# A change to a kernel

A Trainium2 kernel in Tile. Each change is traced through the code before it is run; then its result is given, and at the end why.

## The inputs

From the reference program:

~~~python
D_MODEL = 1024
BATCH = 1
SEQ = 2048
DEPTH = 1
D_MIX = D_MODEL
D_MLSTM = D_MIX // 2
D_POOL = D_MIX - D_MLSTM
N_MLSTM_HEADS = 4
HEAD_DIM = D_MLSTM // N_MLSTM_HEADS
POOL_WINDOWS = (2, 4, 8, 16)
N_POOL_GROUPS = len(POOL_WINDOWS)
POOL_GROUP_DIM = D_POOL // N_POOL_GROUPS
N_DIRS = 2
N_GATE_COLS = N_DIRS * 2 * N_MLSTM_HEADS
D_IN_PROJ = 4 * D_MLSTM + N_GATE_COLS + D_POOL
D_FF = 4 * D_MODEL
CHUNK = 128
EPS = 1e-6
kernel_name = "hybrid_mlstm_pool_adaln_encoder"
_drawn_inputs = setup_inputs
def setup_inputs(seed: int = 0) -> dict:
    key = jax.random.key(seed)
    ks = jax.random.split(key, 17)
    f32 = jnp.float32
    H = N_MLSTM_HEADS
    def nrm(k, shape, scale):
        return jax.random.normal(k, shape, f32) * scale
    x = nrm(ks[0], (BATCH, SEQ, D_MODEL), 1.0)
    c = nrm(ks[1], (BATCH, D_MODEL), 1.0)
    w_ada = nrm(ks[2], (DEPTH, D_MODEL, 6 * D_MODEL), D_MODEL ** -0.5)
    b_ada = nrm(ks[3], (DEPTH, 6 * D_MODEL), 0.02)
    g_mix = 1.0 + nrm(ks[4], (DEPTH, D_MODEL), 0.05)
    w_in = nrm(ks[5], (DEPTH, D_MODEL, D_IN_PROJ), D_MODEL ** -0.5)
    b_igate = nrm(ks[6], (DEPTH, N_DIRS, H), 0.1)
    b_fgate = (jnp.broadcast_to(jnp.linspace(3.0, 6.0, H, dtype=f32), (DEPTH, N_DIRS, H))
               + nrm(ks[7], (DEPTH, N_DIRS, H), 0.1))
    g_head = 1.0 + nrm(ks[8], (DEPTH, D_MLSTM), 0.05)
    w_pool = nrm(ks[9], (DEPTH, N_POOL_GROUPS, POOL_GROUP_DIM, POOL_GROUP_DIM), POOL_GROUP_DIM ** -0.5)
    pool_scale = 1.0 + nrm(ks[10], (DEPTH, D_POOL), 0.1)
    w_out = nrm(ks[11], (DEPTH, D_MIX, D_MODEL), D_MIX ** -0.5)
    g_ffn = 1.0 + nrm(ks[12], (DEPTH, D_MODEL), 0.05)
    w_ff1 = nrm(ks[13], (DEPTH, D_MODEL, D_FF), D_MODEL ** -0.5)
    w_ff2 = nrm(ks[14], (DEPTH, D_FF, D_MODEL), D_FF ** -0.5)
    g_final = 1.0 + nrm(ks[15], (D_MODEL,), 0.05)
    return {"x": x, "c": c, "w_ada": w_ada, "b_ada": b_ada, "g_mix": g_mix, "w_in": w_in,
            "b_igate": b_igate, "b_fgate": b_fgate, "g_head": g_head, "w_pool": w_pool,
            "pool_scale": pool_scale, "w_out": w_out, "g_ffn": g_ffn, "w_ff1": w_ff1,
            "w_ff2": w_ff2, "g_final": g_final}
def setup_inputs(seed=0):
    import zlib
    import numpy as np
    out = dict(_drawn_inputs(seed))
    spreads = {}
    factors = {'b_igate': 8.0, 'g_head': 5.602}
    for name, (base, spread) in spreads.items():
        noise = np.random.default_rng([zlib.crc32(name.encode()), seed]).standard_normal(out[name].shape)
        drawn = base * np.exp(spread * noise) if base else spread * noise
        out[name] = __import__('jax').numpy.asarray(drawn.astype(out[name].dtype))
    for name, factor in factors.items():
        out[name] = (out[name] * factor).astype(out[name].dtype)
    return out
~~~

## The kernel

This version passes the check below. Parts that the changes do not touch are left out, as marked.

~~~python
from contextlib import ExitStack
import concourse.bass as bass
import concourse.tile as tile
from concourse import mybir
from concourse.masks import make_identity
from concourse._compat import with_exitstack
F32 = mybir.dt.float32
F32R = mybir.dt.float32r
BF16 = mybir.dt.bfloat16
AF = mybir.ActivationFunctionType
ALU = mybir.AluOpType
PSUM = bass.MemoryType.PSUM
DRAM = bass.MemoryType.DRAM
P = 128
D = 1024
T = 2048
KT = D // P
NT = T // P
NB = T // 512
H = 4
# ... lines 21 to 27 left out
VG = 272
@with_exitstack
def block_kernel(ctx, tc, x, x_t, cb, w_ada, b_ada, g_mix, g_ffn, g_head, p_scale, w_col, w_vg,
                 w_v2, w_o, w_1, w_2, w_pool, b_gate, edge, g_fin, out):
    nc = tc.nc
    ve, sc, gp, pe, dma = nc.vector, nc.scalar, nc.gpsimd, nc.tensor, nc.sync.dma_start
    def asf(ap):
        return ap.bitcast(F32)
    dram = ctx.enter_context(tc.tile_pool(name="dram", bufs=1, space=DRAM))
    const = ctx.enter_context(tc.tile_pool(name="const", bufs=1))
    big = ctx.enter_context(tc.tile_pool(name="big", bufs=7))
    mix = ExitStack()
    wev = mix.enter_context(tc.tile_pool(name="wev", bufs=3))
    big8 = mix.enter_context(tc.tile_pool(name="big8", bufs=1))
    wq = mix.enter_context(tc.tile_pool(name="wq", bufs=2))
    wp = mix.enter_context(tc.tile_pool(name="wp", bufs=2))
    psA = mix.enter_context(tc.tile_pool(name="psA", bufs=2, space=PSUM))
    def raw(name, n=D):
        t = wp.tile([P, D], F32, tag="raw", name=name, bufs=3)
# ... lines 47 to 59 left out
    def small(name, src, n):
        t = const.tile([P, n], F32, name=name)
        dma(t, src)
        return t
    c_bc = wp.tile([P, D], F32, tag="bc", name="c_bc", bufs=1)
# ... lines 65 to 67 left out
    s1 = const.tile([P, KT], F32, name="s1")
    s2 = const.tile([P, KT], F32, name="s2")
    G2 = const.tile([P, 2, P], F32, name="G2")
    rstd2 = const.tile([P, NT], F32, name="rstd2")
    def late_consts():
        return (small("gffn", g_ffn, KT), small("ghead", g_head, H), small("pscale", p_scale, 4),
                small("bgate", b_gate, 2))
    dma_act = nc.scalar.dma_start
    qk_d = [[dram.tile([P, 2, 512], F32, name=f"qkd{h}_{b}") for b in range(NB)] for h in range(H)]
# ... lines 77 to 90 stand in the diff
    def mod_sum(j, w):
        ve.scalar_tensor_tensor(w, w, 1.0, c_bc, ALU.mult, ALU.mult, accum_out=mod[:, j:j + 1])
    def mod_col(j):
        w = raw(f"ada{j}")
        dma(w, w_ada[j])
        mod_sum(j, w)
        ve.tensor_tensor(mod[:, j:j + 1], mod[:, j:j + 1], bada[:, j:j + 1], ALU.add)
    def rstd_of(dst, ss, n):
        m = dst.shape[1]
        gp.tensor_scalar(dst, ss, 1.0 / n, EPS, ALU.mult, ALU.add)
        gp.tensor_tensor(dst, dst, mhalf[:, :m], ALU.pow)
    Hh, Hl = [None] * NB, [None] * NB
    with tc.tile_pool(name="pv", bufs=1) as pv, tc.tile_pool(name="psV", bufs=2, space=PSUM) as psV:
        ts = []
        for i in range(4):
            t = pv.tile([P, D], F32, tag="xt", name=f"xt{i}", bufs=4)
# ... lines 107 to 109 left out
        gmix = small("gmix", g_mix, KT)
        ada = []
        for k in range(0, KT, 2):
            w = big.tile([P, 4, D], F32, tag="big", name=f"ada_{k}")
# ... lines 114 to 116 left out
            if k == 0:
                vraw = big.tile([P, 4 * D], F32, tag="big", name="vraw")
                vgr = vraw[:, :KT * VG].rearrange("p (a n) -> p a n", a=KT)
                dma(vgr, w_vg)
            if k == 2:
                v2r = [vraw[:, KT * VG:KT * VG + D], raw("v2r")]
# ... lines 123 to 127 left out
        for n in range(2):
            q = slice(512 * n, 512 * n + 512)
            ps = tp(f"c{n}")
            pe.matmul(ps, ones[0:1, :], c_row[:, q], start=True, stop=True)
            sc.activation(sgc[:, q], ps, AF.Sigmoid)
            ve.tensor_tensor(c_bc[:, q], ps, sgc[:, q], ALU.mult)
        bsc = pv.tile([P, KT], F32, name="bsc")
        ve.tensor_scalar(bsc, bada[:, 8:16], 1.0, None, ALU.add)
        def stats(i, t):
            ss = rstd2[:, i:i + 1]
            junk = evt(f"jk{i}").bitcast(BF16)
            ins = sc.activation(junk[:, :D], t, AF.Square, accum_out=ss)
            if i == 0:
                tc.keep_in_program_order(ins)
            rstd_of(ss, ss, D)
# ... lines 143 to 149 stand in the diff
                i = 4 * b + j
                t = raw(f"xs{i}")
                dma(t, x[i * P:(i + 1) * P, :])
                ve.tensor_scalar(dg[:, j], ident, stats(i, t), None, ALU.mult)
            h_tiles(b)
            xk = []
            for q in range(4):
                t = pv.tile([P, 2, 512], F32, tag="xt", name=f"xk{b}_{q}", bufs=4)
# ... lines 158 to 165 left out
        def split_k(b, k, src):
            hf = pv.tile([P, 512], F32, tag="hf", name=f"hf{b}_{k}", bufs=2)
            sc.activation(hf, src, AF.Identity, bias=mod[:, k:k + 1], scale=s1[:, k:k + 1])
            sc.copy(Hh[b][:, k, :], hf)
            ve.tensor_tensor(Hl[b][:, k, :], hf, asf(Hh[b][:, k, :]), ALU.subtract)
# ... lines 171 to 176 left out
        def norm_later(b, rb, xk, k):
            ve.tensor_tensor(xk[k], xk[k], rb, ALU.mult)
            split_k(b, k, xk[k])
        vgh, vgl, v2h, v2l = [], [], [], []
        def vg_weights(p2):
            hh = pv.tile([P, 2, VG], F32R, name=f"vgh{p2}")
            hl = pv.tile([P, 2, VG], F32R, name=f"vgl{p2}")
            r = vgr[:, 2 * p2:2 * p2 + 2]
            tc.keep_in_program_order(sc.copy(hh, r))
            ve.tensor_tensor(hl, r, asf(hh), ALU.subtract)
            vgh.extend((hh[:, 0], hh[:, 1]))
            vgl.extend((hl[:, 0], hl[:, 1]))
        def v2_weights(p4):
            hh = wq.tile([P, 4, 256], F32R, tag="whi", name=f"v2h{p4}")
            hl = wq.tile([P, 4, 256], F32R, tag="wlo", name=f"v2l{p4}")
            tc.keep_in_program_order(sc.copy(hh, v2r[p4]))
            ve.tensor_tensor(hl, v2r[p4], asf(hh), ALU.subtract)
            v2h.extend(hh[:, a] for a in range(4))
            v2l.extend(hl[:, a] for a in range(4))
        vacc = {}
        def vg_mm(i, k):
# ... lines 198 to 206 left out
            hh, hl = Hh[b][:, k, j * P:(j + 1) * P], Hl[b][:, k, j * P:(j + 1) * P]
            st, en = k == 0, k == KT - 1
            pe.matmul(pa[:, :VG], hh, vgh[k], start=st, stop=False)
            pe.matmul(pb[:, :256], hh, v2h[k], start=st, stop=False)
            pe.matmul(pa[:, :VG], hh, vgl[k], start=False, stop=False)
            pe.matmul(pb[:, :256], hh, v2l[k], start=False, stop=False)
# ... lines 213 to 257 left out
    def gate_rows(pg):
# ... lines 259 to 261 left out
        ps = tp("gT")
# ... lines 263 to 267 left out
        sc.activation(t0, t0, AF.Exp, scale=-1.0)
        sc.activation(t0, t0, AF.Ln, bias=1.0)
# ... lines 270 to 281 left out
        ps = tp("gL")
        pe.transpose(ps[0:1, 0:P], lasts[:, 0:1], ident)
        pe.transpose(ps[0:1, P:2 * P], lasts[:, 1:2], ident)
        rows = pg.tile([1, 4, P], F32, name="g_rows")
# ... lines 286 to 298 left out
        ps = tp("gM")
# ... lines 300 to 313 left out
        sc.activation(a, u, AF.Exp, bias=mp)
# ... lines 315 to 317 left out
        sc.activation(wk, v, AF.Exp, bias=ul)
        sc.activation(m_, m_, AF.Exp, scale=-1.0)
# ... lines 320 to 322 left out
        ps = tp("gC")
# ... lines 324 to 332 left out
        ps = tp("gD")
        pe.matmul(ps[:, 0:P], ones, dd, start=True, stop=True)
        ve.tensor_copy(decb, ps[:, 0:P])
    def col_weights(ci):
        r = raw(f"wr{ci}").rearrange("p (k n) -> p k n", k=KT)
        dma(r, w_col[ci])
        hh = wq.tile([P, KT, P], F32R, tag="whi", name=f"wh{ci}")
        hl = wq.tile([P, KT, P], F32R, tag="wlo", name=f"wl{ci}")
        sc.copy(hh, r)
        ve.tensor_tensor(hl, r, asf(hh), ALU.subtract)
        return hh, hl
    def col_mm(ci, b, w):
        hh, hl = w
        ps = mm(f"c{ci}_{b}")
        for k in range(KT):
            pe.matmul(ps, hh[:, k], Hh[b][:, k], start=k == 0, stop=False)
            pe.matmul(ps, hh[:, k], Hl[b][:, k], start=False, stop=False)
            pe.matmul(ps, hl[:, k], Hh[b][:, k], start=False, stop=k == KT - 1)
            if k in (2, 5, 7):
                yield
        return ps
    def mod_row(j0):
        return mod_d[j0:j0 + KT, :].rearrange("(o a) n -> o (a n)", o=1).broadcast_to([P, D])
    with tc.tile_pool(name="pu", bufs=2) as pu, tc.tile_pool(name="psU", bufs=2, space=PSUM) as psU:
        wpl = pu.tile([P, 4, P], F32, name="wpl", bufs=1)
        dma(wpl, w_pool)
        edgec = pu.tile([P, 64], F32, name="edgec", bufs=1)
        dma(edgec, edge)
        pgs = ExitStack()
        pg = pgs.enter_context(tc.tile_pool(name="pg", bufs=1))
        gates = gate_rows(pg)
        w = col_weights(15)
        for g in (3, 2, 1, 0):
            win = WIN[g]
            hw = win // 2
            u = pu.tile([P, T + 16], F32, tag="u", name=f"u{g}")
            gp.memset(u[:, 0:8], 0.0)
            gp.memset(u[:, T + 8:T + 16], 0.0)
            for b in range(NB):
# ... lines 372 to 380 left out
                sc.copy(u[:, 8 + 512 * b:8 + 512 * b + 512], ps)
# ... lines 382 to 384 left out
            s = pu.tile([P, T + 16], F32, tag="s", name=f"s{g}", bufs=1)
            n = T + 15
            ve.tensor_tensor(s[:, 0:n], u[:, 0:n], u[:, 1:n + 1], ALU.add)
            d = 2
            while d < win:
                n -= d
                ve.tensor_tensor(s[:, 0:n], s[:, 0:n], s[:, d:n + d], ALU.add)
                d *= 2
            s = s[:, 8 - hw:8 - hw + T]
            ve.tensor_tensor(s[:, 0:8], s[:, 0:8], edgec[:, 16 * g:16 * g + 8], ALU.mult)
# ... lines 395 to 401 stand in the diff
            for n in range(2):
                ps = psU.tile([P, 512], F32, tag="y", name=f"wof{g}_{n}")
                pe.matmul(ps, wpl[:, g], wr[:, 512 * n:512 * n + 512], start=True, stop=True)
                e = evt(f"woe{g}_{n}")[:, :512]
                sc.copy(e, ps)
                dma(wo_d[g][:, 512 * n:512 * n + 512], e)
            for j in MODS[g]:
                mod_col(j)
        pgs.close()
        for k in range(KT):
            ve.scalar_tensor_tensor(s2[:, k:k + 1], mod[:, 32 + k:33 + k], 1.0, gffn[:, k:k + 1],
                                    ALU.add, ALU.mult)
    with tc.tile_pool(name="ps_", bufs=2) as sp, tc.tile_pool(name="psS", bufs=1, space=PSUM) as psS:
        def qk_proj(h, C):
            def k_post(b, ps):
                vt = sp.tile([P, 4, 129], F32, tag="va", name=f"va{h}_{b}", bufs=2)
                dma(vt, v_d[b][h])
                e = evt(f"k{h}_{b}")[:, :512]
                sc.copy(e, ps)
                dma(qk_d[h][b][:, 1, :], e)
                yield
# ... lines 423 to 428 left out
                kb = sp.tile([P, 4, P], F32, tag="kb", name=f"kb{h}_{b}", bufs=1)
                r1 = r0 + 64
                ve.tensor_tensor(kb, pt, wkcol[:, r1:r1 + 4].unsqueeze(2).broadcast_to([P, 4, P]), ALU.mult)
                ve.tensor_tensor(kf, pt, wkcol[:, r0:r0 + 4].unsqueeze(2).broadcast_to([P, 4, P]), ALU.mult)
                dma(kw_d[h][b], kf)
                yield
                for j0 in (3, 1):
                    kv = psS.tile([P, 2, 256], F32, tag="kv", name=f"kvb{h}_{4 * b + j0}")
                    for j in (j0, j0 - 1):
# ... lines 438 to 442 left out
                        Cn = sp.tile([P, 129], F32, tag="Cb", name=f"Cb{h}_{c}", bufs=17)
                        if c == NT - 1:
                            ve.tensor_copy(Cn, kvj)
                        else:
                            ve.scalar_tensor_tensor(Cn, C[c], decb[:, r1 + j:r1 + j + 1], kvj,
                                                    ALU.mult, ALU.add)
                        C[c - 1] = Cn
                    yield
            def q_post(b, ps):
                e = evt(f"q{h}_{b}")[:, :512]
                sc.mul(e, ps, float(P) ** -0.5)
# ... lines 454 to 459 left out
            for n in range(2 * NB):
                is_k = (n < NB) == (h == 0)
                b = NB - 1 - n % NB if is_k else n % NB
# ... lines 463 to 480 left out
        def scan(h, Cb):
            X = {}
            def s0(c):
# ... lines 484 to 499 left out
                X[c].update(W=ua[:, 0], A=ua[:, 1])
            def s1(c):
                x_ = X[c]
                W, A = x_["W"], x_["A"]
# ... lines 504 to 508 left out
                sc.activation(W[:, 0], W[:, 0], AF.Exp, bias=vcol[:, r0:r0 + 1])
                sc.activation(W[:, 1], W[:, 1], AF.Exp, bias=vcol[:, 64 + r0:65 + r0])
                S = psS.tile([P, 512], F32, tag="S", name=f"S{h}_{c}")
                pe.matmul(S[:, 0:P], x_["k"], x_["q"], start=True, stop=True)
                ve.tensor_tensor(W, W, S[:, 0:P].unsqueeze(1).broadcast_to([P, 2, P]), ALU.mult)
                ve.tensor_tensor(A, A, x_["q"].unsqueeze(1).broadcast_to([P, 2, P]), ALU.mult)
            def s2(c):
                x_ = X[c]
                W, A, v = x_["W"], x_["A"], x_["v"]
                a = c % 2
                r0 = h * NT + c
                num = psS.tile([P, 2, 256], F32, tag="num", name=f"n{h}_{c}", bufs=2)
                Cf = X.get("C")
                pe.matmul(num[:, 0, 0:129], W[:, 0], v, start=True, stop=c == 0)
                if c > 0:
                    pe.matmul(num[:, 0, 0:129], A[:, 0], Cf, start=False, stop=True)
                pe.matmul(num[:, 1, 0:129], W[:, 1], v, start=True, stop=c == NT - 1)
                if c < NT - 1:
                    pe.matmul(num[:, 1, 0:129], A[:, 1], Cb[c], start=False, stop=True)
                    kv = psS.tile([P, 2, 256], F32, tag="kv", name=f"kvf{h}_{c}")[:, 0, 0:129]
                    pe.matmul(kv, x_["w"], v, start=True, stop=True)
# ... lines 530 to 532 left out
                    else:
                        ve.scalar_tensor_tensor(Cn, Cf, decb[:, r0:r0 + 1], kv, ALU.mult, ALU.add)
# ... lines 535 to 538 left out
                ve.scalar_tensor_tensor(den.unsqueeze(2), num[:, :, P:P + 1], -1.0, den.unsqueeze(2),
                                        ALU.mult, ALU.max)
                ve.reciprocal(den, den)
                if a == 0:
                    X["hm"] = sp.tile([P, 2, P], F32, tag="hm", name=f"hm{h}_{c}", bufs=2)
                    X["ss"] = sp.tile([P, 2], F32, tag="ss", name=f"hss{h}_{c}")
                hm, ss = X["hm"], X["ss"]
                ve.tensor_scalar(hm[:, a], num[:, 0, 0:P], den[:, 0:1], None, ALU.mult)
                ve.scalar_tensor_tensor(hm[:, a], num[:, 1, 0:P], den[:, 1:2], hm[:, a], ALU.mult, ALU.add)
                jk = sp.tile([P, P], BF16, tag="jk", name=f"jk{h}_{c}", bufs=1)
                sc.activation(jk, hm[:, a], AF.Square, accum_out=ss[:, a:a + 1])
                if a == 1:
                    rstd_of(ss, ss, P)
                    ve.tensor_tensor(hm, hm, ss.unsqueeze(2).broadcast_to([P, 2, P]), ALU.mult)
                    X[c]["hm"] = hm
            def s3(c):
                b, j = divmod(c, 4)
                hm = X[c]["hm"]
                pt = tp(f"hT{h}_{c}")
                pe.transpose(pt[:, 0:P], hm[:, 0], ident)
                pe.transpose(pt[:, P:2 * P], hm[:, 1], ident)
                if j == 1:
                    X["e"] = sp.tile([P, 512], F32, tag="hme", name=f"hme{h}_{b}", bufs=1)
# ... lines 562 to 568 stand in the diff
            s1(0)
            for c in range(NT + 2):
                if c + 2 < NT:
                    s0(c + 2)
                if c + 1 < NT:
                    s1(c + 1)
                yield
                if c < NT:
                    s2(c)
                yield
                if 2 <= c and c % 2 == 1:
                    s3(c - 2)
                yield
        def o_proj(h):
            w = col_weights(8 + h)
            for b in range(NB):
                ps = yield from col_mm(8 + h, b, w)
                e = evt(f"o{h}_{b}")[:, :512]
                sc.copy(e, ps)
                dma_act(o_d[b][:, h, :], e)
        def out_sums(gt1):
            for k in range(4):
                rows = [raw(f"os{h}_{k}") for h in range(2)]
                for h, src in enumerate((w_o[k], wo_d[k])):
                    dma(rows[h], src)
                yield
                for h in range(2):
                    ve.tensor_tensor(rows[h], rows[h], gt1, ALU.mult)
                    yield
                b11, b12, b21, b22 = [r[:, 512 * n:512 * n + 512] for r in rows for n in range(2)]
                for place, b in ((0, b11), (1, b21), (5, b22)):
                    dma(wot_d[place, :, k], b)
                yield
                for place, dst, x_, y_ in ((3, b11, b12, b11), (4, b12, b22, b12), (2, b22, b22, b11),
                                           (6, b21, b21, b22)):
                    ve.tensor_tensor(dst, x_, y_, ALU.subtract)
                    yield
                    dma(wot_d[place, :, k], dst)
        def chain(*gs):
            for g in gs:
                yield from g
        Cb = [None] * NT
        for _ in qk_proj(0, Cb):
# ... lines 612 to 615 left out
        sc.copy(me[0:48, 0:P], mt[0:48, 0:P])
        dma(mod_d, me[0:48, 0:P])
        gt1 = wp.tile([P, D], F32, tag="bc", name="gt1", bufs=1)
        dma(gt1, mod_row(16))
        osum = out_sums(gt1)
        for h in range(H):
            Cn = [None] * NT
            if h + 1 < H:
                fill = qk_proj(h + 1, Cn)
            else:
                fill = chain(*(o_proj(i) for i in range(H)))
# ... lines 627 to 630 left out
                    next(fill, None)
                if h > 0 and n % 4 == 0:
                    next(osum, None)
            for _ in fill:
                pass
            Cb = Cn
    gstack.close()
    mix.close()
# ... lines 639 to 683 stand in the diff
            yield from load(rows)
            T = {}
            for n in (0, 2, 1, 3):
                x_, y_ = {0: (b12, b11), 2: (b22, b12), 1: (b22, T.get(0)), 3: (b21, T.get(1))}[n]
                T[n] = j4(f"t{n}")
                ve.tensor_tensor(T[n], x_, y_, ALU.subtract)
                yield
                dma(stores[n], T[n])
        def w_sums(c, k):
            def load(rows):
                for h in range(2):
                    dma(rows[h], w_2[8 * c + 4 * h + k])
                for _ in range(4):
                    yield
                ve.tensor_tensor(rows[0], rows[0], gt2, ALU.mult)
                yield
                dma(tw_d[c][0, :, k], rows[0][:, 0:512])
                ve.tensor_tensor(rows[1], rows[1], gt2, ALU.mult)
                yield
# ... lines 703 to 710 stand in the diff
        def product(ps, A, B, start):
            (ah, al), (bh, bl) = A, (B[:, 0], B[:, 1])
            for k in range(4):
                for n, (a, b) in enumerate(((ah, bh), (ah, bl), (al, bh))):
# ... lines 715 to 758 stand in the diff
                elif i == 3:
                    self.c22 = e2(f"{n}c22")
# ... lines 761 to 772 stand in the diff
            EARLY = {-2: (0, 0), 1: (0, 1), 3: (1, 1), 9: (1, 0)}
            def residual(self, h, g):
                t = self.acc[h, g] = e2(f"{self.name}acc{h}{g}")
                dma(t, self.place(h, g))
            def post(self, i, ps, slot):
                h, g = self.PLACE[i]
                t = self.acc[h, g]
                ve.tensor_tensor(t, ps, t, ALU.add)
                if i in self.LAST:
                    self.done(i, h, g, t, slot)
            def square(self, h, g, t):
                if h not in self.ss:
                    self.ss[h] = pf.tile([P, 2], F32, tag="ss", name=f"{self.name}ss{h}", bufs=4)
                junk = pf.tile([P, 512], BF16, tag="junk", name=f"{self.name}j{h}{g}")
                sc.activation(junk, t, AF.Square, accum_out=self.ss[h][:, g:g + 1])
            def rstd(self, h):
# ... lines 789 to 812 stand in the diff
                t = 8 * self.s + 4 * h + self.j
# ... lines 814 to 922 stand in the diff
            for job in active:
# ... lines 924 to 943 stand in the diff
    def cols(v):
        return np.ascontiguousarray(v.reshape(-1, P).T)
    w_in = a["w_in"][0].reshape(KT, P, 2576).transpose(1, 0, 2)
    order = list(range(0, 1024, P)) + list(range(1536, 2048, P)) + list(range(2064, 2576, P))
    edge = np.ones((4, 16), np.float32)
    for g, w in enumerate(WIN):
        h = w // 2
# ... lines 951 to 957 left out
    d = {
        "x": a["x"][0],
        "x_t": a["x"][0].T.reshape(KT, P, NB, 512).transpose(2, 0, 1, 3),
        "cb": a["c"],
        "w_ada": a["w_ada"][0].T.reshape(48, P, D),
# ... lines 963 to 970 left out
        "w_o": a["w_out"][0].reshape(KT, P, D),
        "w_1": a["w_ff1"][0].reshape(KT, P, NF, P).transpose(2, 1, 0, 3).reshape(NF, P, D),
        "w_2": a["w_ff2"][0].reshape(NF, P, D),
        "w_pool": a["w_pool"][0].transpose(2, 0, 1),
        "b_gate": bg,
        "edge": np.broadcast_to(edge.reshape(1, 64), (P, 64)),
        "g_fin": a["g_final"].reshape(1, D),
    }
    return {k: np.ascontiguousarray(v, dtype=v.dtype) for k, v in d.items()}
def kernel(**inputs):
# ... lines 981 to 984 left out
    arrays, args = {}, []
    for name, v in _layout({k: np.asarray(v) for k, v in inputs.items()}).items():
        arrays[f"in_{name}"] = v
        args.append(nc.dram_tensor(f"in_{name}", v.shape, mybir.dt.from_np(v.dtype),
                                   kind="ExternalInput").ap())
    args.append(nc.dram_tensor("out_0_dram", _OUT, F32, kind="ExternalOutput").ap())
    with tile.TileContext(nc) as tc:
        block_kernel(tc, *args)
    r = run_bass_kernel_spmd(nc, [arrays], core_ids=[0])
    return r.results[0]["out_0_dram"].reshape(1, T, D)
~~~

## The check

Each version is built for the chip and then run in the instruction-level simulator with its race detector on. The run must end, and the outputs must be finite and agree with the reference within bounds. A version can fail by a data race, a semaphore race, a deadlock, NaN or inf, wrong values, a read of memory that it has not written, or a refusal by the build. The simulator fills memory that was never written with NaN and refuses most reads of bytes that still belong to an earlier tile. Tile gives a tile its slot at its first write; tiles of one tag take their slots in the order in which the code first writes them, while other ready work may be reordered; a deadlock over slots is found when the kernel is built.

## Change 1, to the kernel above

~~~diff
--- before.py
+++ after.py
@@ -77,14 +77,13 @@
     kw_d = [[dram.tile([P, 4, P], F32, name=f"kwd{h}_{b}") for b in range(NB)] for h in range(H)]
     v_d = [dram.tile([H, P, 4, 129], F32, name=f"vd{b}") for b in range(NB)]
     o_d = [dram.tile([P, H, 512], F32, name=f"od{b}") for b in range(NB)]
-    hm_d = [dram.tile([P, H, 512], F32, name=f"hmd{b}") for b in range(NB)]
-    yb_d = [dram.tile([P, 4, 512], F32, name=f"ybd{b}") for b in range(NB)]
+    y_d = [dram.tile([P, KT, 512], F32, name=f"yd{b}") for b in range(NB)]
     ua_d = dram.tile([H * NT, 2, 2, P], F32, name="uad")
     mod_d = dram.tile([48, P], F32, name="modd")
     wot_d = dram.tile([7, P, 4, 512], F32, name="wotd")
     wo_d = [dram.tile([P, D], F32, name=f"wod{g}") for g in range(4)]
     xa_d = [[dram.tile([P, 2, D], F32, name=f"xad{c}_{q}") for q in range(8)] for c in range(4)]
-    h2_d = [dram.tile([P, KT, 512], F32, name=f"h2d{b}") for b in range(NB)]
+    h2_d = [dram.tile([2, P, KT, 512], F32, name=f"h2d{s}") for s in range(2)]
     th_d = [dram.tile([4, P, 4, 512], F32, name=f"thd{s}") for s in range(2)]
     tw_d = [dram.tile([7, P, 4, 512], F32, name=f"twd{c}") for c in range(4)]
     a_d = [[dram.tile([4, P, 2, 8, P], F32, name=f"ad{c}_{s}") for s in range(2)] for c in range(4)]
@@ -143,7 +142,7 @@
             return ss
         def h_tiles(b):
             Hh[b] = big.tile([P, KT, 512], F32R, tag="big", name=f"Hh{b}")
-            Hl[b] = (big8 if b == NB - 1 else big).tile([P, KT, 512], F32R, tag="big", name=f"Hl{b}")
+            Hl[b] = (big if b else big8).tile([P, KT, 512], F32R, tag="big", name=f"Hl{b}")
         def later_block(b):
             dg = evt(f"dg{b}")[:, :512].rearrange("p (j n) -> p j n", j=4)
             for j in range(4):
@@ -395,7 +394,7 @@
             ve.tensor_tensor(s[:, T - 8:T], s[:, T - 8:T], edgec[:, 16 * g + 8:16 * g + 16], ALU.mult)
             ve.scalar_tensor_tensor(s, s, 1.0 / win, u[:, 8:8 + T], ALU.mult, ALU.subtract)
             for b in range(NB):
-                dma(yb_d[b][:, g, :], s[:, 512 * b:512 * b + 512])
+                dma(y_d[b][:, 4 + g, :], s[:, 512 * b:512 * b + 512])
             wr = raw(f"wor{g}")
             dma(wr, w_o[4 + g])
             ve.tensor_scalar(wr, wr, pscale[:, g:g + 1], None, ALU.mult)
@@ -562,7 +561,7 @@
                 e = X["e"]
                 sc.mul(e[:, (j - 1) * P:(j + 1) * P], pt[:, 0:2 * P], ghead[:, h:h + 1])
                 if j == 3:
-                    dma(hm_d[b][:, h, :], e)
+                    dma(y_d[b][:, h, :], e)
             s0(0)
             s0(1)
             yield
@@ -639,45 +638,42 @@
     BANK = "xyxzxzx"
     FIRST = (0, 1, 3)
     NP = len(BANK)
-    with (tc.tile_pool(name="prow", bufs=1) as prow, tc.tile_pool(name="pe2", bufs=10) as pe2, tc.tile_pool(name="pal", bufs=8) as pal,
-          tc.tile_pool(name="px4", bufs=2) as px4,
-          tc.tile_pool(name="pr4", bufs=4) as pr4, tc.tile_pool(name="pf", bufs=1) as pf,
-          tc.tile_pool(name="psT", bufs=2, space=PSUM) as psT,
-          tc.tile_pool(name="psF", bufs=1, space=PSUM) as psF):
+    SUMS = {0: 2, 3: 4, 5: 5}
+    with ExitStack() as fs:
+        def room(name, bufs=1, **kw):
+            return fs.enter_context(tc.tile_pool(name=name, bufs=bufs, **kw))
+        pe2, pal, px5, pr4, pah, pf = (room("pe2", 12), room("pal", 4), room("px5", 5), room("pr4", 4),
+                                       room("pah", 4), room("pf"))
+        psT, psF = room("psT", 2, space=PSUM), room("psF", space=PSUM)
+        fh = ExitStack()
+        half = [fh.enter_context(tc.tile_pool(name="phO", bufs=5))]
         def e2(name):
             return pe2.tile([P, 512], F32, tag="e2", name=name)
         def r4(name):
             return pr4.tile([P, D], F32, tag="r4", name=name)
-        def x4(name):
-            return px4.tile([P, D], F32, tag="x4", name=name)
-        def row(name, src):
-            t = prow.tile([P, D], F32, tag="row", name=name)
-            dma(t, src)
-            return t
+        def x5(name):
+            return px5.tile([P, D], F32, tag="x5", name=name)
         def j4(name):
-            return pf.tile([P, 512], F32, tag="s2", name=name, bufs=6)
+            return half[0].tile([P, 512], F32, tag="h2", name=name)
+        def s4(name):
+            return pf.tile([P, 512], F32, tag="s2", name=name, bufs=2)
         def bank(c, name):
             if c == "t":
                 return psT.tile([P, 512], F32, tag=c, name=name)
             return psF.tile([P, 512], F32, tag=c, name=name, bufs={"x": 3, "y": 1, "z": 2}[c])
-        def split(src, name):
-            hl = pal.tile([P, 4, P], F32R, tag="al", name=f"{name}l")
-            hh = pf.tile([P, 4, P], F32R, tag="ah", name=f"{name}h", bufs=8)
-            s3 = src.rearrange("p (k n) -> p k n", k=4)
-            sc.copy(hh, s3)
-            ve.tensor_tensor(hl, s3, asf(hh), ALU.subtract)
-            return hh, hl
-        def b_operand(src, name):
-            t = big.tile([P, 2, 4, 512], F32R, tag="big", name=name)
-            for k in range(0, 4, 2):
-                r = r4(f"r{name}_{k}").rearrange("p (k n) -> p k n", k=2)
-                dma(r, src[:, k:k + 2])
-                sc.copy(t[:, 0, k:k + 2], r)
-                ve.tensor_tensor(t[:, 1, k:k + 2], r, asf(t[:, 0, k:k + 2]), ALU.subtract)
-            return t
         later = {}
         def at(slot, f, *args):
             later.setdefault(slot, []).append((f, args))
+        def high(dst, src):
+            sc.copy(dst, src)
+        def low(dst, src, hi):
+            ve.tensor_tensor(dst, src, asf(hi), ALU.subtract)
+        def b_tile(name):
+            return big.tile([P, 2, 4, 512], F32R, tag="big", name=name)
+        def b_part(r, src, k):
+            dma(r, src[:, k:k + 2])
+        def r_b(name):
+            return r4(name).rearrange("p (k n) -> p k n", k=2)
         def b_sums(load, stores):
             rows = [r4(f"j{n}") for n in range(2)]
             b11, b12, b21, b22 = [r[:, 512 * n:512 * n + 512] for r in rows for n in range(2)]
@@ -703,8 +699,16 @@
                 dma(tw_d[c][1, :, k], rows[1][:, 0:512])
                 dma(tw_d[c][5, :, k], rows[1][:, 512:])
             return b_sums(load, [tw_d[c][n, :, k] for n in (3, 2, 4, 6)])
+        def h_sums(s, k):
+            def load(rows):
+                for h in range(2):
+                    dma(rows[h].rearrange("p (h n) -> p h n", h=2),
+                        h2_d[s][:, :, 4 * h + k].rearrange("h p n -> p h n"))
+                for _ in range(4):
+                    yield
+            return b_sums(load, [th_d[s][n, :, k] for n in range(4)])
         def h_src(s):
-            lo, hi, t = h2_d[2 * s], h2_d[2 * s + 1], th_d[s]
+            lo, hi, t = h2_d[s][0], h2_d[s][1], th_d[s]
             return [lo[:, 0:4], lo[:, 4:8], t[1], t[0], t[2], hi[:, 4:8], t[3]]
         def w_src(c):
             return [tw_d[c][n] for n in range(NP)]
@@ -715,44 +719,62 @@
                     pe.matmul(ps, a[:, k], b[:, k], start=start and k == 0 and n == 0,
                               stop=k == 3 and n == 2, skip_group_check=not start)
         class Quad:
-            LOAD = {-9: 0, -7: 1}
-            READY, EARLY = {}, {}
+            LOAD = {-7: 0, -5: 1}
+            SIGM, GATE, EARLY = {}, {}, {}
+            def __init__(self):
+                self.rows, self.A, self.ps, self.acc, self.ss = {}, {}, {}, {}, {}
             def load(self, h):
-                t = self.rows[h] = (x4, r4)[h](f"{self.name}w{h}")
+                t = self.rows[h] = x5(f"{self.name}w{h}")
                 dma(t, self.src(h))
-            def prep(self, i):
-                n = self.name
-                (a11, a12), (a21, a22) = ((r[:, :512], r[:, 512:]) for r in (self.rows[0], self.rows[1]))
+            def blocks(self):
+                return [r[:, 512 * n:512 * n + 512] for r in (self.rows[0], self.rows[1]) for n in range(2)]
+            def sums_of(self, i):
                 if i == 2:
-                    self.s1, self.s2 = j4(f"{n}s1"), j4(f"{n}s2")
+                    a11, a12, a21, a22 = self.blocks()
+                    self.s1, self.s2 = s4(f"{self.name}s1"), s4(f"{self.name}s2")
                     ve.tensor_tensor(self.s1, a21, a22, ALU.add)
                     ve.tensor_tensor(self.s2, self.s1, a11, ALU.subtract)
                 elif i == 4:
+                    a11, a12, a21, a22 = self.blocks()
                     ve.tensor_tensor(a21, a11, a21, ALU.subtract)
                 elif i == 5:
+                    a11, a12, a21, a22 = self.blocks()
                     ve.tensor_tensor(self.s2, a12, self.s2, ALU.subtract)
-                src = (a11, a12, self.s2, self.s1, a21, self.s2, a22)[i] if i > 1 else (a11, a12)[i]
-                self.A[i] = split(src, f"{n}{i}")
+            def operand(self, i):
+                if i < 2:
+                    src = self.rows[0][:, 512 * i:512 * i + 512]
+                else:
+                    a11, a12, a21, a22 = self.blocks()
+                    src = {2: self.s2, 3: self.s1, 4: a21, 5: self.s2, 6: a22}[i]
+                return src.rearrange("p (k n) -> p k n", k=4)
+            def high_of(self, i):
+                hh = pah.tile([P, 4, P], F32R, tag="ah", name=f"{self.name}{i}h")
+                high(hh, self.operand(i))
+                self.A[i] = hh
+            def low_of(self, i):
+                hl = pal.tile([P, 4, P], F32R, tag="al", name=f"{self.name}{i}l")
+                low(hl, self.operand(i), self.A[i])
+                self.A[i] = (self.A[i], hl)
         class First(Quad):
             def __init__(self, s, c, i):
+                super().__init__()
                 self.s, self.c, self.i = s, c, i
                 self.name = f"f{s}{c}{i}"
-                self.rows, self.A, self.ps = {}, {}, {}
             def src(self, h):
                 return w_1[8 * self.c + 4 * h + self.i]
+            def out_(self, t, src, k, h):
+                sc.activation(t, src, AF.Relu)
+                sc.activation(t, t, AF.Square)
+                dma_act(a_d[self.c][self.s][:, :, h, 4 * k + self.i, :].rearrange("j p t -> p j t"),
+                        t.rearrange("p (j t) -> p j t", j=4))
             def post(self, i, ps, slot):
                 n = self.name
-                def out_(t, src, k, h):
-                    sc.activation(t, src, AF.Relu)
-                    sc.activation(t, t, AF.Square)
-                    dma_act(a_d[self.c][self.s][:, :, h, 4 * k + self.i, :].rearrange("j p t -> p j t"),
-                            t.rearrange("p (j t) -> p j t", j=4))
                 if i == 0:
                     self.c11 = e2(f"{n}c11")
                     sc.copy(self.c11, ps)
                 elif i == 1:
                     ve.tensor_tensor(self.c11, ps, self.c11, ALU.add)
-                    out_(self.c11, self.c11, 0, 0)
+                    at(slot + 1, self.out_, self.c11, self.c11, 0, 0)
                 elif i == 2:
                     self.c12 = e2(f"{n}c12")
                     sc.copy(self.c12, ps)
@@ -761,12 +783,12 @@
                     sc.copy(self.c22, ps)
                 elif i == 4:
                     ve.tensor_tensor(self.c22, ps, self.c22, ALU.add)
-                    out_(self.c22, self.c22, 1, 1)
+                    at(slot + 1, self.out_, self.c22, self.c22, 1, 1)
                 elif i == 5:
                     ve.tensor_tensor(self.c12, ps, self.c12, ALU.add)
-                    out_(self.c12, self.c12, 0, 1)
+                    at(slot + 1, self.out_, self.c12, self.c12, 0, 1)
                 else:
-                    out_(e2(f"{n}c21"), ps, 1, 0)
+                    self.out_(e2(f"{n}c21"), ps, 1, 0)
         class Tokens(Quad):
             PLACE = ((0, 0), (0, 0), (0, 1), (1, 1), (1, 1), (0, 1), (1, 0))
             LAST = (1, 4, 5, 6)
@@ -789,24 +811,25 @@
                 ss = self.ss[h]
                 gp.tensor_tensor(ss[:, 0:1], ss[:, 0:1], ss[:, 1:2], ALU.add)
                 rstd_of(ss[:, 0:1], ss[:, 0:1], D)
-                return ss[:, 0:1]
         class Out(Tokens):
-            LOAD = {-11: 0, -9: 1}
-            READY = {-8: 0, -5: 1}
-            KS = ((0, 1), (4, 5), (2, 3), (6, 7))
+            LOAD = {-9: 0, -7: 1}
+            SIGM = {-6: 0, -4: 1}
+            GATE = {-5: 0, -3: 1}
             def __init__(self, s, j):
+                super().__init__()
                 self.s, self.j = s, j
                 self.name = f"o{s}{j}"
-                self.rows, self.A, self.ps, self.acc, self.ss = {}, {}, {}, {}, {}
                 self.ob, self.hf = {}, {}
+                self.js = slice(j * P, (j + 1) * P)
             def load(self, h):
-                b, js = 2 * self.s + h, slice(self.j * P, (self.j + 1) * P)
-                t = self.rows[h] = (x4, r4)[h](f"{self.name}y{h}")
+                b = 2 * self.s + h
+                t = self.rows[h] = x5(f"{self.name}y{h}")
                 self.ob[h] = j4(f"{self.name}ob{h}")
-                for dst, src in ((self.ob[h], o_d), (t[:, :512], hm_d), (t[:, 512:], yb_d)):
-                    dma(dst.rearrange("p (k n) -> p k n", k=4), src[b][:, :, js])
-            def ready(self, h):
+                dma(self.ob[h].rearrange("p (k n) -> p k n", k=4), o_d[b][:, :, self.js])
+                dma(t.rearrange("p (k n) -> p k n", k=KT), y_d[b][:, :, self.js])
+            def sigm(self, h):
                 sc.activation(self.ob[h], self.ob[h], AF.Sigmoid)
+            def gate(self, h):
                 ya = self.rows[h][:, :512]
                 ve.tensor_tensor(ya, ya, self.ob[h], ALU.mult)
             def place(self, h, g):
@@ -814,109 +837,136 @@
                 return x[t * P:(t + 1) * P, 512 * g:512 * g + 512]
             def done(self, i, h, g, t, slot):
                 at(slot + 1, dma, xa_d[0][4 * self.s + self.j][:, h, 512 * g:512 * g + 512], t)
-                self.square(h, g, t)
+                at(slot + 1, self.square, h, g, t)
                 if i < 5:
                     return
-                r = self.rstd(h)
-                def scaled():
-                    for a in (self.acc[h, 0], self.acc[h, 1]):
-                        sc.mul(a, a, r)
-                at(slot + 3, scaled)
+                at(slot + 1, self.rstd, h)
+                at(slot + 2, self.scaled, h)
                 if h:
                     for m in range(4):
-                        at(slot + 6 + m // 2, self.turn, m)
-                    for m in range(2):
-                        at(slot + 7 + m, self.sums, m, slot + 9 + m)
+                        at(slot + 3 + m, self.turn, m)
+                        at(slot + 5 + m, self.put, m)
+                    if not self.s:
+                        for m in range(2):
+                            at(slot + 6 + m, self.sums, m)
+            def scaled(self, h):
+                for a in (self.acc[h, 0], self.acc[h, 1]):
+                    sc.mul(a, a, self.ss[h][:, 0:1])
             def turn(self, m):
                 pt = bank("t", f"{self.name}t{m}")
                 hf = self.hf[m] = j4(f"{self.name}hf{m}")
-                for a, k in enumerate(self.KS[m]):
+                for a in range(2):
+                    k = 2 * m + a
                     c = slice(256 * a, 256 * a + 256)
                     for h in range(2):
                         pe.transpose(pt[:, 256 * a + P * h:256 * a + P * h + P],
                                      self.acc[h, k // 4][:, k % 4 * P:k % 4 * P + P], ident)
                     sc.activation(hf[:, c], pt[:, c], AF.Identity, bias=mod[:, 24 + k:25 + k],
                                   scale=s2[:, k:k + 1])
-                k = self.KS[m][0]
-                hv = hf.rearrange("p (k h n) -> p k h n", k=2, h=2)
+            def put(self, m):
+                hv = self.hf[m].rearrange("p (k h n) -> p k h n", k=2, h=2)
                 for h in range(2):
-                    dma_act(h2_d[2 * self.s + h][:, k:k + 2, self.j * P:(self.j + 1) * P], hv[:, :, h])
-            def sums(self, m, slot):
-                lo, hi = (self.hf[2 * m + n].rearrange("p (k h n) -> p k h n", k=2, h=2) for n in range(2))
+                    dma(h2_d[self.s][h, :, 2 * m:2 * m + 2, self.js], hv[:, :, h])
+            def sums(self, m):
+                lo, hi = (self.hf[m + n].rearrange("p (k h n) -> p k h n", k=2, h=2) for n in (0, 2))
                 b11, b12, b21, b22 = lo[:, :, 0], lo[:, :, 1], hi[:, :, 0], hi[:, :, 1]
-                T = {}
-                for n, t in ((0, 0), (2, 0), (1, 1), (3, 1)):
-                    if n in (0, 1):
-                        tile_ = j4(f"{self.name}T{m}{t}").rearrange("p (z k n) -> p z k n", z=2, k=2)
-                    T[n] = tile_[:, n // 2]
-                    x_, y_ = {0: (b12, b11), 2: (b22, b12), 1: (b22, T[0]), 3: (b21, T.get(1))}[n]
-                    ve.tensor_tensor(T[n], x_, y_, ALU.subtract)
-                k = self.KS[2 * m][0]
+                t = r4(f"{self.name}T{m}").rearrange("p (z k n) -> p z k n", z=4, k=2)
+                for n, x_, y_ in ((0, b12, b11), (2, b22, b12), (1, b22, t[:, 0]), (3, b21, t[:, 1])):
+                    ve.tensor_tensor(t[:, n], x_, y_, ALU.subtract)
+                at(now[0] + 2, self.put_sums, m, t)
+            def put_sums(self, m, t):
                 for n in range(4):
-                    at(slot, dma, th_d[self.s][n, :, k:k + 2, self.j * P:(self.j + 1) * P], T[n])
+                    dma(th_d[self.s][n, :, 2 * m:2 * m + 2, self.js], t[:, n])
         class Second(Tokens):
             def __init__(self, c, s, j):
+                super().__init__()
                 self.c, self.s, self.j = c, s, j
                 self.q = 4 * s + j
                 self.name = f"g{c}{s}{j}"
-                self.rows, self.A, self.ps, self.acc, self.ss = {}, {}, {}, {}, {}
             def src(self, h):
                 return a_d[self.c][self.s][self.j, :, h].rearrange("p k t -> p (k t)")
             def place(self, h, g, c=None):
                 return xa_d[self.c if c is None else c][self.q][:, h, 512 * g:512 * g + 512]
             def done(self, i, h, g, t, slot):
                 if self.c < 3:
-                    at(slot + 2, dma, self.place(h, g, self.c + 1), t)
+                    at(slot + 1, dma, self.place(h, g, self.c + 1), t)
                     return
-                self.square(h, g, t)
-                if i < 5:
-                    return
-                r = self.rstd(h)
+                at(slot + 1, self.square, h, g, t)
+                if i >= 5:
+                    at(slot + 1, self.rstd, h)
+                    at(slot + 2, self.final, h)
+            def final(self, h):
                 row_ = (8 * self.s + 4 * h + self.j) * P
-                def scaled():
-                    for g in range(2):
-                        q = slice(512 * g, 512 * g + 512)
-                        a = self.acc[h, g]
-                        ve.scalar_tensor_tensor(a, a, r, gfin[:, q], ALU.mult, ALU.mult)
-                        dma(out[row_:row_ + P, q], a)
-                at(slot + 1, scaled)
+                for g in range(2):
+                    q = slice(512 * g, 512 * g + 512)
+                    a = self.acc[h, g]
+                    ve.scalar_tensor_tensor(a, a, self.ss[h][:, 0:1], gfin[:, q], ALU.mult, ALU.mult)
+                    dma(out[row_:row_ + P, q], a)
         sets = [([Out(s, j) for s in range(2) for j in range(4)], [wot_d[n] for n in range(NP)], "ob")]
         sets += [([First(s, c, i) for c in range(4) for i in range(4)], h_src(s), f"hb{s}") for s in range(2)]
         sets += [([Second(c, s, j) for s in range(2) for j in range(4)], w_src(c), f"wb{c}") for c in range(4)]
         quads = [(q, m) for m in range(len(sets)) for q in sets[m][0]]
         END = NP * len(quads)
-        swap = {n: quads[n + 1][1] for n in range(len(quads) - 1) if quads[n + 1][1] != quads[n][1]}
-        jobs, t = {}, NP * 9
-        for job in [(w_sums, c, k) for c in range(4) for k in range(4)]:
-            if NP * 22 < t < NP * 25:
-                t = NP * 25
+        ops = {m: {} for m in range(len(sets))}
+        now = [0]
+        parts = {}
+        def load_part(m, i, k):
+            parts[m, i, k] = r_b(f"r{sets[m][2]}_{i}{k}")
+            dma(parts[m, i, k], sets[m][1][i][:, k:k + 2])
+        def high_part(m, i, k):
+            if k == 0:
+                ops[m][i] = b_tile(f"{sets[m][2]}_{i}")
+            high(ops[m][i][:, 0, k:k + 2], parts[m, i, k])
+        def low_part(m, i, k):
+            low(ops[m][i][:, 1, k:k + 2], parts.pop((m, i, k)), ops[m][i][:, 0, k:k + 2])
+        def stage(m, i, t):
+            for n, k in enumerate((0, 2)):
+                at(t - 1 + n, load_part, m, i, k)
+                at(t + 1 + n, high_part, m, i, k)
+                at(t + 2 + n, low_part, m, i, k)
+        def operand(m, i):
+            for k in (0, 2):
+                load_part(m, i, k)
+                high_part(m, i, k)
+                low_part(m, i, k)
+        for n in range(len(quads) - 1):
+            if quads[n + 1][1] != quads[n][1]:
+                for i in range(NP):
+                    stage(quads[n + 1][1], i, NP * n + 2 * i)
+        for i in (5, 6):
+            stage(0, i, 2 * i - 8)
+        SWAP = NP * 10 + 3
+        jobs, t = {}, SWAP
+        for job in [(h_sums, 1, k) for k in range(4)] + [(w_sums, c, k) for c in range(4) for k in range(4)]:
+            for q in (23, 39):
+                if NP * q - 9 < t < NP * (q + 2):
+                    t = NP * (q + 2)
             jobs[t] = job
             t += 10
         active = []
-        ops = {m: {} for m in range(len(sets))}
-        def operand(m, i):
-            ops[m][i] = b_operand(sets[m][1][i], f"{sets[m][2]}_{i}")
         def step(t):
+            now[0] = t
             near = [(t - NP * n, n) + quads[n] for n in range(max(0, (t - 14) // NP), len(quads))
-                    if t - NP * n >= -11]
+                    if t - NP * n >= -9]
             for d, n, q, m in near:
                 if d >= 0 and d % 2 == 0 and d // 2 < NP:
                     i = d // 2
                     if i in FIRST:
                         q.ps[BANK[i]] = bank(BANK[i], f"{q.name}{BANK[i]}")
-                    product(q.ps[BANK[i]], q.A[i], ops[m][i], i in FIRST)
+                    product(q.ps[BANK[i]], q.A.pop(i), ops[m][i], i in FIRST)
                     q.post(i, q.ps[BANK[i]], t)
             for d, n, q, m in near:
-                if d in q.LOAD:
-                    q.load(q.LOAD[d])
+                for when, f in ((q.LOAD, q.load), (q.SIGM, "sigm"), (q.GATE, "gate")):
+                    if d in when:
+                        (f if callable(f) else getattr(q, f))(when[d])
                 if d in q.EARLY:
                     q.residual(*q.EARLY[d])
-                if d in q.READY:
-                    q.ready(q.READY[d])
-                if d % 2 == 0 and 0 <= (d + 6) // 2 < NP:
-                    q.prep((d + 6) // 2)
-                if n in swap and d % 2 and 0 <= (d - 1) // 2 < NP:
-                    operand(swap[n], (d - 1) // 2)
+                if (d + 3) % 2 == 0 and 0 <= (d + 3) // 2 < NP:
+                    q.low_of((d + 3) // 2)
+                if d in SUMS:
+                    q.sums_of(SUMS[d])
+                if (d + 4) % 2 == 0 and 0 <= (d + 4) // 2 < NP:
+                    q.high_of((d + 4) // 2)
             if t in jobs:
                 f, *args = jobs[t]
                 active.append(f(*args))
@@ -924,20 +974,28 @@
                 next(job, None)
             for f, args in later.pop(t, ()):
                 f(*args)
-        for t in range(-11, 0):
+        for n in range(3):
+            x5(f"none{n}")
+        for t in range(-9, 0):
+            if t % 2:
+                operand(0, (t + 9) // 2)
             step(t)
-            if t % 2 == 0:
-                operand(0, (t + 10) // 2)
-        operand(0, 5)
-        operand(0, 6)
-        gt2 = row("gt2", mod_row(40))
-        for t in range(END + NP):
-            if t == NP * 40 - 8:
-                gfin = row("gfin", g_fin.broadcast_to([P, D]))
-            step(t)
-        for t in sorted(later):
-            for f, args in later.pop(t):
-                f(*args)
+        gt2 = gfin = None
+        with tc.manual_schedule():
+            for t in range(END + NP):
+                if t == SWAP:
+                    fh.close()
+                    prow = room("prow")
+                    half[0] = room("phF", 4)
+                    gt2 = prow.tile([P, D], F32, tag="row", name="gt2")
+                    dma(gt2, mod_row(40))
+                if t == NP * 40 - 8 + 3 * NP * 8:
+                    gfin = prow.tile([P, D], F32, tag="row", name="gfin")
+                    dma(gfin, g_fin.broadcast_to([P, D]))
+                step(t)
+            for t in sorted(later):
+                for f, args in later.pop(t):
+                    f(*args)
 _OUT = (T, D)
 def _layout(a):
     import numpy as np
~~~

### Trace

1. Hunks in order.
 - DRAM: `hm_d` and `yb_d` merge into `y_d[b]` [P,8,512]; `h2_d` becomes [2,P,KT,512] per `s`.
 - `h_tiles`: `Hl[0]` goes to `big8`, and `Hl[3]` to `big`.
 - Pool branch and `s3` store into `y_d`.
 - Last phase: pools through `room`. `phO` (5 bufs) is later replaced by `prow` and `phF` (4 bufs). `split` becomes `high_of`/`low_of`, with `pah` 4 and `pal` 4.
 - `h_sums` jobs for s=1; `sums`/`put_sums` for s=0.
 - Posts deferred by `at`; operand swaps by `stage`; all steps from 0 under `tc.manual_schedule()`.

2. `y_d`. Who writes all 8 rows? The pool branch writes `y_d[b][:, 4 + g, :]` for g 0..3, and `s3` writes `y_d[b][:, h, :]` for h 0..3. `Out.load` views a 1024-wide row as k=8, n=128, so `[:, :512]` is the hm half and is the half that `gate` multiplies. Every byte has a writer.

3. `big`. Before the change, Hh0,Hl0,Hh1,Hl1,Hh2,Hl2,Hh3 followed the four ada tiles and `vraw`. Now it is Hh0,Hh1,Hl1,Hh2,Hl2,Hh3,Hl3. That is seven tiles again, with demand no earlier than before. `big8` still shows one tile. Left-out lines hold the order of some reads; nothing printed makes a cycle.

4. SBUF sum in the last phase.
 - Old: 4+20+16+8+16+(12+16+1)=93 KiB plus `ss`.
 - New fixed part: 24+8+20+16+8+(4+1)=81 KiB plus the same `ss`.
 - With `phO` 10 it is 91; with `prow` 4 and `phF` 8 it is 93. Equal to the peak of the passing code, so it fits.
 - PSUM stays at 2+3+1+2=8 banks.
 - `fh` is the last SBUF pool opened, so closing it is in stack order.

5. Is any `phO` tile used after SWAP=73? Out quad 7 starts at 49, its last post is at 61, turns run at 64..67 and puts at 66..69. Jobs first call `j4` from 73. Nothing outlives the close.

6. `pah`, 4 slots. `high_of(i)` runs at d=2i-4 and product i at d=2i, with products first in the step. Quads are 7 apart, so one high starts each step and lives four. At d=3: n-1 holds i6, n holds i2,i3, n+1 gets i0: four. At d=5: i6 of n-1 was just consumed; i3,i4 and i0,i1: four. At d=8: i4 consumed; i5,i6 and i1,i2: four. It is exactly full and never over. `pal` starts at 2i-3, so it needs three.

7. Operand values. Order inside an iteration is low, sums, high.
 - d=0: s1=a21+a22, s2=s1-a11, high 2. d=1: low 2. d=2,3: s1 split.
 - d=3: a21=a11-a21 after s1 was taken. d=5: low 4, then s2=a12-s2, whose earlier value was last read at d=1. d=6,7: operand 5. d=8,9: a22.
 - The next quad writes s1,s2 at this quad's d=7, after `low_of(5)` because `near` ascends in n. Two `s2` slots suffice.

8. `px5`, 5 slots. For Out, row0 lives -9..5 and row1 -7..9. At t=7: row0 of n+1 (-2..12) and n+2 (5..19); row1 of n, n+1 (0) and n+2 (7): five. The next row0 load is at 12, after n's row1 ended at 9 and in the same step after n+1's sums. First and Second need at most four. The three `none` tiles are never written, and slots are taken at first write, so they hold none.

9. `phO` slots. `ob` lives -9..-5 and -7..-3; hf0..hf3 are written at 15..18 and last read at 18,19,19,20. Later `ob` tiles live 12..16, 14..18, 19..23. At 17: ob1,hf0,hf1,hf2. At 18 `gate` frees ob1 before `turn(3)`; four. At 19: ob0,hf1,hf2,hf3. Never above five.

10. `pe2`, 12. Out accumulators live -2..16, 1..18, 3..18, 9..16. At t=16: 3+3+2+2=10; at 17: nine. `ss` needs at most three or four. No slot cycle.

11. `pr4`, 4. In `stage`, k=0 lives t-1..t+2 and k=2 t..t+3, so about three. `sums` tiles live 39..42 for j=3, and stage loads begin at 48. Jobs: 73..143, then 175..255, then 287,297,307. At 175 the parts (6,0) and (6,2) are still live with two new rows: four. At 287 the same: four. A `w_sums` job last reads its rows at start+9, before the next rows at start+10. `phF` sees t0,t2,t1,t3, four tiles per job.

12. `big` in the swap. The last quad reads old operand i at 7n+2i; `high_part` k=0 writes the new tile at 7n+2i+1; the last low is at +3 and the new product at +7. Set 0's operand 5 is staged at 1..5 for product 10, operand 6 at 3..7 for product 12. Operands 0..4 are built before step 0.

13. DRAM producers.
 - `th_d[0]` is stored at 41 and 42 by quad 3; set 1 loads it from 52. `h2_d[0]` puts end at 41; the load is at 48.
 - `h2_d[1]` puts end at 69; `h_sums` starts at 73 and finishes near 112; set 2 loads from 160.
 - `tw_d[0]` is finished by 153, read from 272; `tw_d[3]` is finished by 318.
 - Values: rows give b11=lo k, b12=hi k, b21=lo 4+k, b22=hi 4+k, the same as `sums` with `hf[m]`, `hf[m+2]`. T0=b12-b11, T1=b22-T0, T2=b22-b12, T3=b21-T1 in both, matching `h_src`.

14. Does a norm read its statistic early? `square` is queued before `rstd` at slot+1, `scaled` or `final` at slot+2, and `turn` from slot+3. For h=1 slot is 12: scaled 14, turn 15. The `xa_d` store is queued at slot+1, before the in-place scale; Tile orders that write after the read.

15. `gt2` is loaded at 73, first used by jobs from 113 and last near 316. `gfin` takes the single `row` slot at 440; the first c=3 quad starts at 448. Both are filled before use.

16. Engine legality: GpSimd touches only SBUF, PSUM is read by ScalarE and VectorE, and DMAs touch SBUF and DRAM only. The Trainium skill's PSUM page demands that first matmuls clear the bits of their bank; `FIRST` and `start` are unchanged, and each accumulator has its own bank.

17. Weighing. The riskiest new access is slot reuse under fixed order with `pah` and `px5` exactly full. For `pah` it closes because `product` pops each high before that step's `high_of`, and for `px5` because n's row1 ended at 9, before the next row0 load at 12. What remains is how the unprinted `manual_schedule` and the unwritten tiles behave. The forecast is a pass.

Verdict before the run: it passes the check (chance of passing: 83 in 100).

### Result

The version passed the check.

## Why change 1 passed

A near version deadlocked:

~~~text
DeadlockException: Deadlock detected!
Tile o01s2_6937 (needed by I-6939, InstTensorTensor from kernel.py::735) is waiting for a slot of tag 's2' of pool 'pf' (bufs=2); all of that tag's slots are held by o00s2_6815, o01s1_6936.
If the tiles on a line above must be live at the same time, raise bufs= for their tag or give some of them another tag.
  line 1045, in kernel: with tile.TileContext(nc) as tc:
~~~

From that version to this one:

~~~diff
--- before.py
+++ after.py
@@ -639,4 +639,5 @@
     FIRST = (0, 1, 3)
     NP = len(BANK)
+    SUMS = {0: 2, 3: 4, 5: 5}
     with ExitStack() as fs:
         def room(name, bufs=1, **kw):
@@ -961,7 +962,10 @@
                 if d in q.EARLY:
                     q.residual(*q.EARLY[d])
-                for f, ahead in ((q.low_of, 3), (q.high_of, 4), (q.sums_of, 5)):
-                    if (d + ahead) % 2 == 0 and 0 <= (d + ahead) // 2 < NP:
-                        f((d + ahead) // 2)
+                if (d + 3) % 2 == 0 and 0 <= (d + 3) // 2 < NP:
+                    q.low_of((d + 3) // 2)
+                if d in SUMS:
+                    q.sums_of(SUMS[d])
+                if (d + 4) % 2 == 0 and 0 <= (d + 4) // 2 < NP:
+                    q.high_of((d + 4) // 2)
             if t in jobs:
                 f, *args = jobs[t]
~~~

The tightest place is tag `s2` of pool `pf`: `bufs=2`, two tiles per quad, each quad starting 7 steps after the last. Under `tc.manual_schedule()` the written order is each engine's issue order.

In the near version `sums_of` ran at d+5 = 2i, so `sums_of(2)` came at d=-1, which is the previous quad's d=6. Quad `o00` still had `low_of(5)`, a read of its `s2`, at d=7. At that point `o01s1` had taken one slot, `o00s2` held the other, and the slot that `o01s2` needed could only be freed by an instruction written later. The message names exactly this: `o01s2_6937` waits, the slots are held by `o00s2_6815, o01s1_6936`.

Here `SUMS = {0: 2, 3: 4, 5: 5}` puts `sums_of(2)` at d=0, the previous quad's d=7. `near` visits the older quad first, so its `low_of(5)` precedes the new `s1` and `s2`. The order low, sums, high inside a step also lets `high_of(2)` at d=0 find its sum ready. The sums for 4 and 5 stay at d=3 and d=5, each a step before its high.

The deciding rule, that a slot is reused only after its holder's last access and that fixed order cannot move that access forward, comes from the code and the message.

The trace in hindsight. Step 7 decided it: the next quad writes `s1`,`s2` "at this quad's d=7, after `low_of(5)` because `near` ascends in n". That is the line the near version broke. Step 17 ranks only `pah` and `px5` as full, though `s2` with 2 slots is equally full.
Step 15 is false in one number: `gt2` used "last near 316". The last job starts at 307 and its second multiply by `gt2` is at start+5, 312; the step's conclusion stands.
The other counts recompute, among them 93 KiB, four `pah` tiles, five rows, ten accumulators.
Steps 3 and 17 rested on left-out lines and unprinted `manual_schedule`; the pass settles those doubts for the build and simulator. A chip run is not run.

To carry over. When a hand-ordered software pipeline moves the step at which a stage first writes its tiles, compare that step, and the order within it, with the previous item's last read for every tag whose `bufs` is exactly full.
